# A change to a kernel

A Trainium2 kernel in raw Bass. Each change is traced through the code before it is run; then its result is given, and at the end why.

## The inputs

From the reference program:

~~~python
D_MODEL = 1024
BATCH = 1
SEQ = 256
DEPTH = 1
POOL_WIDTH = D_MODEL // 2
POOL_WINDOWS = (2, 4, 8, 16)
POOL_GROUPS = len(POOL_WINDOWS)
POOL_GC = POOL_WIDTH // POOL_GROUPS
HEAD_DIM = 64
ATTN_HEADS = (D_MODEL // 2) // HEAD_DIM
ATTN_WIDTH = ATTN_HEADS * HEAD_DIM
MOBA_BLOCK = 256
MOBA_TOPK = 3
QUERY_CHUNK = 64
ROPE_THETA = 500000.0
ROT_DIM = HEAD_DIM // 4
N_BRANCH = 2
IN_WIDTH = 2 * POOL_WIDTH + 4 * ATTN_WIDTH + N_BRANCH * D_MODEL
EPS = 1e-6
D_MIX = D_MODEL
RET_HEADS = 4
RET_DK = 128
RET_DV = 128
RET_CHUNK = 128
NSA_HEADS = 8
NSA_KV_GROUPS = 2
NSA_HPG = NSA_HEADS // NSA_KV_GROUPS
NSA_DH = 64
CMP_LEN = 32
CMP_STRIDE = 16
CMP_HID = 256
SEL_BLOCK = 64
SEL_TOPN = 16
WINDOW = 512
Q_BLOCK = 128
FORCED_SCORE = 1e9
ROPE_THETA_2 = 10000.0
PEER_HEADS = 8
PEER_NKEYS = 128
PEER_EXPERTS = PEER_NKEYS * PEER_NKEYS
PEER_TOPK = 16
PEER_DQ = 256
PEER_DHALF = PEER_DQ // 2
PEER_TOK_BLOCK = 128
NORM_EPS = 1e-6
KV_COLS = NSA_KV_GROUPS * NSA_DH
def setup_inputs(seed=0):
    out = dict(first_inputs(seed))
    for name, value in second_inputs(seed + 1).items():
        if name != "x":
            out[name + "_2"] = value
    return out
def setup_inputs(seed=0):
    import zlib
    import numpy as np
    out = dict(_drawn_inputs(seed))
    spreads = {}
    factors = {'b_ada': 8.0,
     'g_norm': 5.375,
     'pool_scale': 4.367,
     'b_ada_2': 3.038,
     'g_norm_mix_2': 7.641,
     'pe_cmp_k_2': 8.0,
     'pe_cmp_v_2': 7.079,
     'w_cmp_k1_2': 3.254,
     'b_cmp_k1_2': 8.0,
     'w_cmp_k2_2': 3.15,
     'b_cmp_v1_2': 40.959,
     'g_norm_ffn_2': 6.717,
     'g_norm_final_2': 7.839}
    for name, (base, spread) in spreads.items():
        noise = np.random.default_rng([zlib.crc32(name.encode()), seed]).standard_normal(out[name].shape)
        drawn = base * np.exp(spread * noise) if base else spread * noise
        out[name] = __import__('jax').numpy.asarray(drawn.astype(out[name].dtype))
    for name, factor in factors.items():
        out[name] = (out[name] * factor).astype(out[name].dtype)
    return out
~~~

## The kernel

This version passes the check below. Parts that the changes do not touch are left out, as marked.

~~~python
from contextlib import ExitStack
import numpy as np
import concourse.bass as bass
from concourse import mybir
F32 = mybir.dt.float32
F32R = mybir.dt.float32r
U32 = mybir.dt.uint32
ALU = mybir.AluOpType
ACT = mybir.ActivationFunctionType
AX = mybir.AxisListType.X
P = 128
T = 256
NT = T // P
D = 1024
C = D // P
EPS = 1e-6
ROOT_D = 32.0
PANEL = C * 512
SLOTS = 4
H = 8
NEG = -1e30
LOWEST = -3e38
NCMP = 15
# ... lines 24 to 29 stand in the diff
REP = P // FEW
NB = TD // BATCH
J0 = 44
STAGE = 8
ROW_BUFFERS = 6
TAKE = 8
SUM_COLUMN = [8 + 7 * k // 4 for k in range(FEW)]
EARLY_ROW = [100 + 2 * k for k in range(ROW_BUFFERS)]
ROW_COLUMN = [SUM_COLUMN[k] + 1 for k in range(FEW - ROW_BUFFERS)]
TAKE_COLUMN = [1 + k // 2 for k in range(TAKE)]
TAKE_COLUMN += [SUM_COLUMN[TAKE * (k // TAKE - 1)] + 1 + k % TAKE for k in range(TAKE, FEW)]
FOLD_COLUMN = 122
LATE_ORDER = [(1, 0), (1, 1), (0, 0), (0, 1)]
TAIL_ROWS = [(0, 0, FEW, 0), (0, FEW, 0, 1), (1, 0, 0, 0), (1, FEW, FEW, 1)]
LAST_BATCH = P - 4
GATE_LOAD = [10 + 16 * k for k in range(4)]
GATE_SUM = [20 + 16 * k for k in range(4)]
GATE_ROW = [48, 80]
GATE_ADD = [54, 86]
UP_SPLIT = 4
GS_GROUP = 2
POOL_UP = []
DVE_UP = list(range(P))
# ... lines 53 to 62 left out
STREAM += [("in2", 5, PANEL, "pe"), ("in2b", None, C * 280, "pe"), ("in2", 4, PANEL, "pe"),
# ... lines 64 to 80 left out
def ada_after(order, done):
    out = []
    while done[0] < len(ADA) and ADA[done[0]] < order:
        out.append(ADA[done[0]])
        done[0] += 1
    return out
def steps():
# ... lines 88 to 147 left out
    out.extend(("sum", last, c) for c in range(4, C))
# ... lines 149 to 237 left out
HIGH_AT = [("hT3", 0), ("G", 14336), ("G", 7168), ("hT3", 0), ("G", 14336), ("G", 7168), ("G", 12288)]
HIGH_AT += [(("hT3", 0), ("G", 14336), ("G", 2048))[k % 3] for k in range(13)]
HIGH_AT += [("ring", 1536), ("hT3", 0), ("G", 9216), ("ring", 1536)]
HIGH_AT += [("hT3", 0), ("G", 7168), ("ring", 1536), ("G", 12288)]
HIGH_AT += [("G", 2048), ("G", 7168), ("G", 12800), ("ring", 1536), ("G", 5120), ("ring", 5632)]
HIGH_AT += [("G", 2048), ("G", 7168), ("ring", 1536), ("hT3", 0), ("G", 7168), ("ring", 1536), ("hT3", 0), ("G", 7168)]
HIGH_AT += [("G", 2048), ("G", 5120), ("hT3", 0), ("ring", 5632)]
# ... lines 245 to 292 left out
    pack = lambda xs: np.ascontiguousarray(np.concatenate([np.asarray(x, f) for _, x in xs], 1))
    offsets = {}
    for xs in (parts, keep):
        at = 0
        for name, x in xs:
            offsets[name] = (at, x.shape[1])
            at += x.shape[1]
    return pack(parts), pack(keep), np.ascontiguousarray(band.reshape(P, -1), dtype=f), offsets
def program(nc, d, out):
    offsets = d["offsets"]
    with ExitStack() as ctx:
        address = {}
        def sb(name, cols):
            address[name] = (nc.sbuf_base + 31) // 32 * 32
            return ctx.enter_context(nc.sbuf_tensor(name, [P, cols], F32))
        sem = lambda name: ctx.enter_context(nc.semaphore(name))
        G = sb("G", P * T)
        ring = sb("ring", (RAW + 2 * SPLIT) * D)
        x = sb("x", NT * D)
        hT3 = sb("hT3", C * T)
        rows = sb("rows", 3 * D)
        gateA, gfin, gateB = (rows[:, k * D:(k + 1) * D] for k in range(3))
        n_tab, n_keep = d["tab"].shape[1], d["keep"].shape[1]
# ... lines 316 to 321 stand in the diff
        gs_r = over("gs_r", "x", 0, 2 * GS_GROUP * (2 * TD + FEW))
        wq_high_r = over("wq_high_r", "G", TMP + 9216, 3 * HALF)
        wq_low_r = over("wq_low_r", "G", 0, TMP)
        places = {place: over(f"{place[0]}_{place[1]}_r", place[0], place[1] + (TMP if place[0] == "G" else 0), HALF)
                  for place in dict.fromkeys(HIGH_AT + SPLIT_ROWS)}
# ... lines 327 to 333 stand in the diff
            if len(dims) == 1:
                return v
            names = "abcd"[:len(dims)]
            sizes = {names[k]: dims[k] for k in range(1, len(dims))}
            return v.rearrange(f"p ({' '.join(names)}) -> p {' '.join(names)}", **sizes)
        def table(name, *dims):
            at, n = offsets[name]
            return view(keep if name in ("ident", "iota", "ones", "lane") else tab, at, *(dims or (n,)))
        slot = [view(G, k * PANEL, PANEL) for k in range(SLOTS)]
        tmp = lambda off, *dims: view(G, TMP + off, *dims)
        rtm = lambda off, *dims: view(ring, off, *dims)
        ident, ones = table("ident"), table("ones")
        rope1 = table("rope1", 2, NT, 8)
        ropeR = table("ropeR", 2, NT, 64)
        ropeN = table("ropeN", 2, NT, 32)
        decay = table("decay", 4, 3 * P)
        mask = table("mask")
        cmpadd, cmpok = table("cmpadd", NT, NCMP), table("cmpok", NT, NCMP)
        acc = [view(tab, n_tab + 512 * k, 512) for k in range(2)]
        gate2 = view(tab, offsets["decay"][0], D)
        xv = view(x, 0, NT, D)
        hT = [tmp(0, C, T), tmp(0, C, T), tmp(5120, C, T)]
        x0_high, x0_low = (view(places[p], 0, C, T) for p in SPLIT_ROWS[:2])
        x1_high, x1_low = (view(places[p], 0, C, T) for p in (("ring", 3584), ("G", 0)))
        up_high = [view(places["ring", 5632], 1024 * k, 4, T) for k in range(2)]
        up_rows_low = [view(places["G", 0], 1024 * k, 4, T) for k in range(2)]
        mT_high = [view(places[p], 0, C, T) for p in (("G", 5120), ("ring", 3584))]
        mT_low = [view(places[p], 0, C, T) for p in (("ring", 5632), ("G", 0))]
        xn = [tmp(12288, NT, D), tmp(9216, NT, D), tmp(9216, NT, D)]
        row = view(G, TMP + 2048, 512)[0:1, :]
# ... lines 364 to 371 left out
        pbuf = [rtm(384 * k, 384) for k in range(2)] + [rows[:, 0:384]]
# ... lines 373 to 380 left out
        kv_twice = view(hT3, 0, 4, NT, 2 * P)
# ... lines 382 to 394 left out
        def col(*dims):
            n = int(np.prod(dims))
            v = view(small, s_at[0], *dims)
# ... lines 398 to 417 left out
        v16, i16u = tmp(8192, NT, 16, K16), tmp(8704, NT, 16, K16)
        cand = tmp(9728, H, K16, K16)
        eq = tmp(11776, H, K16, K16)
        tv = tmp(13824, H, K16)
        tju = tmp(13952, H, K16)
        taf = tmp(14208, 2, H, K16)
        sel3 = tmp(14464, 3, NT, P)
        sm8 = tmp(15232, H)
        stage = tmp(15360, 2, STAGE, FEW)
        row_buffer = [tmp(8192 + k * D, D) for k in range(ROW_BUFFERS)]
        few = tmp(14336, D)
        flat = view(tab, 6 * BATCH * P, P)
        row_id, z_id, row_w, row_z = (view(tab, 6 * BATCH * P + P + FEW * k, FEW) for k in range(4))
        O1 = [view(hot_r, 512 * k, BATCH, P) for k in range(2)]
        O2 = [view(hot_r, 1024 + 1024 * k, BATCH, 2, P) for k in range(2)]
        picks = view(x, D, 2, T)
        w_low = [view(x, 512 * k, BATCH, P) for k in range(2)]
        w_both = view(w_both_r, 0, 2, T)
        gate_half = view(tab, 0, 4, 512)
        gate_acc = [view(tab, 2048 + 512 * k, 512) for k in range(2)]
        gs = [view(gs_r, GS_GROUP * (2 * TD + FEW) * k, GS_GROUP, 2 * TD + FEW) for k in range(2)]
        raw = view(ring, 0, RAW, D)
# ... lines 440 to 445 stand in the diff
        z_few = nc.dram_tensor("z_few", (P, P, FEW), F32, kind="Internal").ap()
        z_cells = z_few.rearrange("i j (f o) -> (i j f) o", o=1)
        up_rows = d["up"].rearrange("j i d -> (j i) d")
        iota = table("iota")
        pair = [None] + [ctx.enter_context(nc.psum_tensor(f"banks{2 * b}", [P, 1024], F32)) for b in (1, 2)]
        ps = [ctx.enter_context(nc.psum_tensor(f"bank{b}", [P, 512], F32)) for b in (0, 1, 6, 7)]
        ps = ps[0:2] + [pair[1 + b // 2][:, (b % 2) * 512:(b % 2) * 512 + 512] for b in range(4)] + ps[2:4]
        wpair = [view(pair[1 + b], 0, BATCH, 2, P) for b in range(2)]
        row_sum = pair[1][:, :]
        full = [sem(f"bank{b}_full") for b in range(6)]
        freed = [sem(f"bank{b}_freed") for b in range(6)]
        panel_in = [[sem(f"panel_in{k}_{half}") for half in range(2)] for k in range(SLOTS)]
        first_in = sem("first_in")
        row_full, row_copied, row_cols, start_cols = sem("row_full"), sem("row_copied"), sem("row_cols"), sem("start_cols")
        squares = sem("squares")
        x_turned = sem("x_turned")
        x_added, xg_ready, squares_b = sem("x_added"), sem("xg_ready"), sem("squares_b")
        consts_in, tables_in, band_in = sem("consts_in"), sem("tables_in"), sem("band_in")
        gateA_in, w2_in = sem("gateA_in"), sem("w2_in")
        x_in, twice_ready = sem("x_in"), sem("twice_ready")
        acc_ready = sem("acc_ready")
        dve_chain = sem("dve_chain")
        var_ready, rstd_ready, xn_ready = sem("var_ready"), sem("rstd_ready"), sem("xn_ready")
        c2_exp, half_set = sem("c2_exp"), sem("half_set")
        mod_ready = sem("mod_ready")
        smax, sexp, snorm = sem("smax"), sem("sexp"), sem("snorm")
        pv_done = sem("pv_done")
        o_freed, ret_merged, stats_done = sem("o_freed"), sem("ret_merged"), sem("stats_done")
        y_ready, y_pool_ready = sem("y_ready"), sem("y_pool_ready")
        merged_ready = sem("merged_ready")
        x_ready, kc_cleared, ret_normed = sem("x_ready"), sem("kc_cleared"), sem("ret_normed")
        blk_ready, cmp_ready, cmpe, cmpp = sem("blk_ready"), sem("cmp_ready"), sem("cmpe"), sem("cmpp")
        ret_copied = sem("ret_copied")
        ret_p, ret_done, gn_var, gn_rstd = sem("ret_p"), sem("ret_done"), sem("gn_var"), sem("gn_rstd")
        sel_ready = sem("sel_ready")
        wexp, wexp_in = sem("wexp"), sem("wexp_in")
        selT_full = sem("selT_full")
        raw_in = [sem(f"raw_in{k}") for k in range(RAW)]
        high_ready, low_ready = sem("high_ready"), sem("low_ready")
        up_low_dve, up_low_pool = sem("up_low_dve"), sem("up_low_pool")
# ... lines 486 to 491 stand in the diff
        split_high, split_low, split_low_dve, split_part = (sem(f"split_{k}") for k in ("high", "low", "low_dve", "part"))
        up_high_ready, m_high_ready = sem("up_high_ready"), sem("m_high_ready")
        x1_high_ready, x1_low_ready = sem("x1_high_ready"), sem("x1_low_ready")
        h_high_ready, h_low_ready = sem("h_high_ready"), sem("h_low_ready")
        col_done, gelu_done = sem("col_done"), sem("gelu_done")
        picks_copied, w_added, w_low_copied = sem("picks_copied"), sem("w_added"), sem("w_low_copied")
        x_saved, x_reloaded = sem("x_saved"), sem("x_reloaded")
        hot_ready, w_full = sem("hot_ready"), sem("w_full")
        w_done, w_copied, z_done = sem("w_done"), sem("w_copied"), sem("z_done")
        gs_high, gs_low = sem("gs_high"), sem("gs_low")
        gate_in, gate_step, gate_full = sem("gate_in"), sem("gate_step"), sem("gate_full")
        sum_done, gated, y2_ready, squares2 = sem("sum_done"), sem("gated"), sem("y2_ready"), sem("squares2")
        out_ready, stored = sem("out_ready"), sem("stored")
        ring_free = sem("ring_free")
        def head_buffer(hh):
            return hh % 2 if hh < H else hh % 3
        def bank_to_fill(eng, s):
            b, _, before, _ = USE[s]
            if before:
                eng.wait_ge(freed[b], before)
            return ps[b]
        def bank_full(ins, s):
# ... lines 514 to 550 left out
        def unit_views(k):
            n, half = UNITS[k]
            at = (n % SLOTS) * PANEL
            if STREAM[n][0] in ("poolup", "attnup"):
                cols = slice(half * 512, (half + 1) * 512)
                raw_half, low = (view(v, at, 4, D)[:, :, cols] for v in (G, wq_low_r))
                words = HALF
            else:
                words = STREAM[n][2] // 2
                raw_half, low = (view(v, at + half * words, 4, words // 4) for v in (G, wq_low_r))
            high = view(places[HIGH_AT[k]], 0, 4, words // 4)
# ... lines 562 to 576 left out
        def wq_half(h):
# ... lines 578 to 580 left out
            high = view(wq_high_r, ((h + 1) % 3) * HALF, HALF)
            return n, slot[n % SLOTS][:, part], high, view(wq_low_r, at, HALF)
        def with_weights(j):
            return BATCH * sum(column < j for column in KEEP_COLUMN)
        def late_columns(j):
            return sum(with_weights(k) > 0 for k in range(j + 1))
# ... lines 587 to 597 left out
        def _(sp):
# ... lines 599 to 625 left out
            for n in range(RAW, 2 * P):
# ... lines 627 to 632 left out
                if RAW + STAGE - 1 <= n < P + RAW and (n - RAW + 1) % STAGE == 0:
                    m = (n - RAW + 1) // STAGE - 1
                    sp.wait_ge(gelu_done, STAGE * (m + 1))
                    sp.dma_start(z_few[:, m * STAGE:(m + 1) * STAGE, :], stage[:, m % 2]).then_inc(z_stored[m % 2], 16)
# ... lines 637 to 644 left out
            sp.wait_ge(col_done, P + 64)
# ... lines 646 to 657 left out
        def _(pool):
# ... lines 659 to 699 left out
            def take(k):
                m = k // TAKE
                if k == 0:
                    for half in range(2):
                        pool.wait_ge(z_stored[half], 16 * (P // STAGE // 2))
# ... lines 705 to 728 left out
        def _(act):
# ... lines 730 to 734 left out
            for t in range(NT):
                nc.scalar.activation(xn[0][:, t, :], xv[:, t, :], ACT.Copy, scale=rstd[:, t:t + 1]).then_inc(xn_ready, 1)
            act.wait_ge(row_full, 1)
            nc.scalar.activation(row, ps[6][0:1, :], ACT.Copy).then_inc(row_copied, 1)
# ... lines 739 to 747 left out
            def x0_high_part(t, half):
                evacuated(act, ("xT", 0, t, half))
                c, tok = slice(4 * half, 4 * half + 4), slice(t * P, (t + 1) * P)
                nc.scalar.activation(x0_high[:, c, tok], hT[0][:, c, tok], ACT.Copy).then_inc(x0_high_ready, 1)
            def unit_high(k):
# ... lines 753 to 763 left out
                nc.scalar.activation(high, raw_half, ACT.Copy).then_inc(split_high, 1)
            def expert_high(n):
                act.wait_ge(raw_in[n % RAW], 16 * (n // RAW + 1))
                nc.scalar.activation(split_parts(n)[:, 0, :], raw[:, n % RAW, :], ACT.Copy).then_inc(high_ready, 1)
            def query_high(h):
# ... lines 769 to 775 left out
                nc.scalar.activation(high, raw_half, ACT.Copy).then_inc(wq_high, 1)
            for s in STEPS:
# ... lines 778 to 781 left out
                elif kind == "xT" and s[1] > 0:
# ... lines 783 to 786 left out
                    dst, ready = (x1_high, x1_high_ready) if b == 1 else (h_high, h_high_ready)
# ... lines 788 to 809 left out
                elif kind == "xout":
                    act.wait_ge(rstd_ready, 3)
                    for t in range(NT):
                        nc.scalar.activation(xv[:, t, :], xg[:, t, :], ACT.Copy, scale=r_pair[:, t, 0:1]).then_inc(x_ready, 1)
                elif kind == "twice":
                    k, which = s[1], (0, 1, 2, 4)[(2, 0, 1, 3)[s[1]]]
                    for t in range(NT):
# ... lines 817 to 819 left out
                        nc.scalar.activation(dst, src.unsqueeze(2).to_broadcast([P, 2, 2, 64]), ACT.Copy).then_inc(twice_ready, 1)
                elif kind == "proj":
# ... lines 822 to 824 left out
                    elif name == "in1" and i in (4, 0):
                        src = bank_read(act, s)
                        dst = v_nat if i == 4 else u_nat
                        bank_free(nc.scalar.activation(dst[:, t, :], src[:, :], ACT.Copy), s)
                    elif name == "in1" and i in (5, 1):
# ... lines 830 to 832 left out
                        bank_free(nc.scalar.activation(z[:, t, :], src[:, :], ACT.Copy, scale=0.5), s)
# ... lines 834 to 840 left out
                    elif name == "in2" and i == 2:
                        src = bank_read(act, s)
                        bank_free(nc.scalar.activation(v_nat[:, t, :], src[:, :], ACT.Copy), s)
                    elif name == "in2" and i == 3:
                        src = bank_read(act, s)
                        nc.scalar.activation(eza[:, t, :], src[:, :], ACT.Tanh, scale=0.5)
                        bank_free(nc.scalar.activation(za[:, t, :], src[:, :], ACT.Copy, scale=0.5), s)
                elif kind == "qkT" or kind == "rT":
                    src = bank_read(act, s)
                    dst = qkT[:, s[1], :, s[2] * P:(s[2] + 1) * P]
                    bank_free(nc.scalar.activation(dst, src[:, :].rearrange("p (c n) -> p c n", c=4), ACT.Copy), s)
                elif kind == "nqT":
                    src = bank_read(act, s)
                    dst = nqT[:, :, s[1] * P:(s[1] + 1) * P]
                    bank_free(nc.scalar.activation(dst, src[:, :].rearrange("p (c n) -> p c n", c=4), ACT.Copy), s)
                elif kind == "kvT":
                    src = bank_read(act, s)[:, :].rearrange("p (g n) -> p g n", g=2)
                    dst = kvT[:, s[1], :, :]
                    if s[1] < 2:
                        nc.scalar.activation(dst[0:64, :, :], src[0:64, :, :], ACT.Copy)
                        ins = nc.scalar.activation(dst[64:P, :, 0:T - 1], src[64:P, :, 1:T], ACT.Copy)
                    else:
                        ins = nc.scalar.activation(dst, src, ACT.Copy)
# ... lines 864 to 866 left out
                elif kind == "pT":
# ... lines 868 to 871 left out
                    bank_free(nc.scalar.activation(ptbuf[hh % 2], src[:, 0:384], ACT.Copy), s)
                elif kind == "poolT":
                    src = bank_read(act, s)
                    bank_free(nc.scalar.activation(dT[:, 2 * s[1]:2 * s[1] + 2, :],
                                                   src[:, :].rearrange("p (g n) -> p g n", g=2), ACT.Copy), s)
                elif kind in ("oT", "upT"):
                    src = bank_read(act, s)
                    dst = up_high[1 if kind == "oT" else 0][:, :, s[1] * P:(s[1] + 1) * P]
                    nc.scalar.activation(dst, src[:, :].rearrange("p (c n) -> p c n", c=4), ACT.Copy).then_inc(up_high_ready, 1)
                elif kind == "mT":
# ... lines 882 to 884 left out
                    nc.scalar.activation(dst, src[:, :].rearrange("p (c n) -> p c n", c=4), ACT.Copy).then_inc(m_high_ready, 1)
# ... lines 886 to 888 left out
                elif kind == "retC":
                    act.wait_ge(ret_done, 4)
                    for t in range(NT):
                        nc.scalar.activation(merged[1][:, t, 0:512], ps[4 + t][:, :], ACT.Copy).then_inc(ret_copied, 1)
                elif kind == "hid":
                    src = bank_read(act, s)[0:2 * NCMP, 0:2 * P].rearrange("p (c n) -> p c n", c=2)
                    bank_free(nc.scalar.activation(hid_nat[0:2 * NCMP, s[1]], src, ACT.Copy), s)
# ... lines 896 to 901 left out
                elif kind == "cmpK":
                    src = bank_read(act, s)
                    act.wait_ge(kc_cleared, 1)
                    for odd in range(2):
                        rows = slice(64 * odd, 64 * odd + 64)
                        ins = nc.scalar.activation(kcT[rows, :, odd, :],
                                                   src[rows, 0:30].rearrange("p (g n) -> p g n", g=2), ACT.Copy)
                    bank_free(ins, s)
                elif kind == "cmpV":
                    src = bank_read(act, s)
                    bank_free(nc.scalar.activation(vcomp[0:NCMP, :, :], src[0:NCMP, 0:128]
                                                   .rearrange("p (g e) -> p g e", g=2), ACT.Copy), s)
# ... lines 914 to 916 left out
                elif kind == "cmpT":
                    src = bank_read(act, s)
                    bank_free(nc.scalar.activation(pcT[:, s[1], :], src[:, 0:P], ACT.Copy), s)
                elif kind == "peerq":
                    if s[1] % 2 == 0 and s[1] < 6:
                        for h in (s[1] + 2, s[1] + 3):
                            query_high(h)
                    elif s[1] == 6:
                        for n in range(SPLIT):
                            expert_high(n)
                    src = bank_read(act, s)
                    bank_free(nc.scalar.activation(qpT[:, 2 * s[1]:2 * s[1] + 2, :],
                                                   src[:, :].rearrange("p (g n) -> p g n", g=2), ACT.Copy), s)
                elif kind == "peers":
                    src = bank_read(act, s)
                    t, part = divmod(s[1], 4)
                    bank_free(nc.scalar.activation(s_all[:, t, 4 * part:4 * part + 4, :],
                                                   src[:, :].rearrange("p (g n) -> p g n", g=4), ACT.Copy), s)
                if kind == "wout":
                    _, b, half, t = s
                    k, c = 4 * b + 2 * t + half, slice(half * 512, (half + 1) * 512)
                    act.wait_ge(x_added, k + 1)
                    ins = nc.scalar.activation(xn[1][:, t, c], xv[:, t, c], ACT.Square, accum_out=sqx[:, t, half:half + 1])
                    if b == 0:
                        act.wait_ge(xg_ready, k + 1)
                        ins = nc.scalar.activation(ps[4 + 2 * half + t][:, :], xg[:, t, c], ACT.Square, accum_out=sqg[:, t, half:half + 1])
                    ins.then_inc(squares_b, 1)
                if s == ("proj", "in2", 4, 1):
# ... lines 945 to 951 stand in the diff
                    nc.scalar.activation(zbuf[:, 0:done], src[:, 0:done], ACT.Gelu_apprx_tanh)
                if done < TD:
                    nc.scalar.activation(Gv[:, j, done:TD], src[:, done:TD], ACT.Gelu_apprx_tanh)
                if j % STAGE == 0 and m >= 2:
                    act.wait_ge(z_stored[m % 2], 16 * (m // 2))
                ins = nc.scalar.activation(stage[:, m % 2, j % STAGE, :], src[:, TD:T], ACT.Gelu_apprx_tanh)
                ins.then_inc(gelu_done, 1)
            def copy_low(m):
                act.wait_ge(w_full, m + 1)
                if m >= 2:
                    act.wait_ge(w_added, m - 1)
                nc.scalar.activation(w_low[m % 2], wpair[m % 2][:, :, 1, :], ACT.Copy).then_inc(w_low_copied, 1)
            def keep_weights(m):
                act.wait_ge(w_added, m + 1)
                lo = before_weights(m)
                src = wpair[m % 2][:, :, 0, :].rearrange("p t j -> p j t")
                nc.scalar.activation(Gv[:, lo:P, m * BATCH:(m + 1) * BATCH], src[:, lo:P, :], ACT.Copy).then_inc(w_copied, 1)
# ... lines 969 to 974 stand in the diff
                    act.wait_ge(x_saved, 16)
                    act.wait_ge(selT_full, 1)
                    nc.scalar.activation(w_both[:, 0, :], pick[2], ACT.Copy).then_inc(picks_copied, 1)
                    nc.scalar.activation(picks, ps[4][:, :].rearrange("p (r t) -> p r t", r=2), ACT.Copy).then_inc(picks_copied, 1)
                if j == J0 - 4:
                    act.wait_ge(wexp_in, 1)
                    nc.scalar.activation(sel3[:, 2], sel3[:, 2], ACT.Exp).then_inc(wexp, 1)
                    nc.scalar.activation(dummy[:, 2:3], ones[:, 0:1], ACT.Gelu_apprx_tanh)
                if j in BATCH_COLUMN:
                    copy_low(BATCH_COLUMN.index(j))
                if j in KEEP_COLUMN:
                    keep_weights(KEEP_COLUMN.index(j))
            act.wait_ge(w_done, NB)
            for n in range(P):
                if n < SPLIT:
                    act.wait_ge(col_done, P - SPLIT + n + 1)
                else:
                    act.wait_ge(col_done, P + max(n - UP_SPLIT + 1, 0))
                expert_high(P + n)
                if n % GS_GROUP == 0:
                    k, part = n // GS_GROUP, slice(n, n + GS_GROUP)
                    if k >= 2:
                        act.wait_ge(col_done, P + GS_GROUP * (k - 1))
                    if late_columns(n + GS_GROUP - 1):
                        act.wait_ge(z_done, late_columns(n + GS_GROUP - 1))
                    nc.scalar.activation(gs[k % 2][:, :, 0:TD], Gv[:, part, :], ACT.Copy)
                    nc.scalar.activation(gs[k % 2][:, :, TD:TD + FEW], Gv[:, part, 0:FEW], ACT.Copy).then_inc(gs_high, 1)
            act.wait_ge(few_added, 2)
            for half in range(2):
                c = slice(half * 512, (half + 1) * 512)
                act.wait_ge(sum_done, half + 1)
                nc.scalar.activation(few[0:FEW, c], ps[6 + half][FEW:P, :], ACT.Copy).then_inc(few_moved, 1)
# ... lines 1007 to 1012 left out
        def _(pe_):
# ... lines 1014 to 1029 left out
            def make_row():
                w = slot[ROWS[0] % SLOTS].rearrange("p (c n) -> p c n", c=C)
                for half in range(2):
                    wait_panel(pe_, ROWS[0], (half,))
                    for c in range(4 * half, 4 * half + 4):
                        ins = mm(ps[6][0:1, :], c1[:, c:c + 1], w[:, c, :], start=(c == 0), stop=(c == C - 1))
# ... lines 1036 to 1060 left out
            def products(k, outs, x_high, x_low, chunk, x_ready, thirds=(0, 1, 2)):
                _, w_high, w_low = unit_views(k)
                begins, ends = chunk == 0, UNIT_END[k] in STEPS
                if 0 in thirds:
                    pe_.wait_ge(split_high, k + 1)
                    x_ready(0)
                    for o, tok, _ in outs:
                        for c in range(4):
                            mm(o, x_high[:, chunk + c, tok], w_high[:, c, :], start=(begins and c == 0), stop=False,
                               skip_group_check=True)
                if 1 in thirds:
                    x_ready(1)
                    for o, tok, _ in outs:
                        for c in range(4):
                            mm(o, x_low[:, chunk + c, tok], w_high[:, c, :], start=False, stop=False, skip_group_check=True)
# ... lines 1076 to 1078 left out
                for o, tok, step in outs:
                    for c in range(4):
                        ins = mm(o, x_high[:, chunk + c, tok], w_low[:, c, :], start=False, stop=(ends and c == 3),
                                 skip_group_check=True)
# ... lines 1083 to 1086 left out
            def row_high(units, o, tok, x_high, x_ready):
                for k in units:
# ... lines 1089 to 1092 left out
                    for c in range(4):
                        mm(o, x_high[:, 4 * half + c, tok], w_high[:, c, :], start=(half == 0 and c == 0), stop=False,
                           skip_group_check=True)
                    wait_low(pe_, k)
                    for c in range(4):
                        mm(o, x_high[:, 4 * half + c, tok], w_low[:, c, :], start=False, stop=False, skip_group_check=True)
            def row_low(units, o, tok, x_low, x_ready):
                for k in units:
# ... lines 1101 to 1103 left out
                    for c in range(4):
                        ins = mm(o, x_low[:, 4 * half + c, tok], w_high[:, c, :], start=False, stop=(half == 1 and c == 3),
                                 skip_group_check=True)
# ... lines 1107 to 1118 left out
            for s in STEPS:
# ... lines 1120 to 1230 left out
                elif kind == "pv":
# ... lines 1232 to 1247 left out
                    mm(ps[6][:, cols], pt[:, 0:P], v[0], start=first, stop=last, skip_group_check=True)
                    mm(ps[7][:, cols], pt[:, P:2 * P], v[0], start=first, stop=False, skip_group_check=True)
                    mm(ps[7][:, cols], pt[:, 2 * P:3 * P], v[1], start=False, stop=last, skip_group_check=True)\
                        .then_inc(pv_done, 1)
                elif kind == "poolT":
# ... lines 1253 to 1258 left out
                    for k in range(2):
                        g = 2 * half + k
                        mm(bank[:, k * T:(k + 1) * T], u_nat[:, 0, g * P:(g + 1) * P], band[:, 0, g, :],
                           start=True, stop=False, skip_group_check=True)
                        ins = mm(bank[:, k * T + P:(k + 1) * T], u_nat[:, 1, g * P:(g + 1) * P], band[:, 1, g, P:T],
                                 start=False, stop=True, skip_group_check=True)
# ... lines 1265 to 1381 left out
                elif kind == "retO":
# ... lines 1383 to 1389 left out
                    mm(ps[4][:, c], r[:, 0:P], v_nat[:, 0, c], start=True, stop=True, skip_group_check=True)
                    mm(ps[5][:, c], r[:, P:T], v_nat[:, 0, c], start=True, stop=False, skip_group_check=True)
                    mm(ps[5][:, c], r[:, T:3 * P], v_nat[:, 1, c], start=False, stop=True, skip_group_check=True)\
# ... lines 1393 to 1398 left out
                elif kind == "cmpO":
# ... lines 1400 to 1402 left out
                    mm(ps[6 + t][:, :], pcT[:, t, :], vbd.rearrange("p h e -> p (h e)"), start=False, stop=False,
                       skip_group_check=True)
                elif kind == "peerq":
# ... lines 1406 to 1410 left out
                    for half in range(2):
# ... lines 1412 to 1416 left out
                        for g, (o, q) in enumerate(outs):
                            for c in range(4):
                                mm(o, high[:, c, q], h_high[:, 4 * half + c, :], start=(half == 0 and c == 0 and g % 2 == 0),
                                   stop=False, skip_group_check=True)
                        pe_.wait_ge(wq_low, h + 1)
                        for o, q in outs:
                            for c in range(4):
                                mm(o, low[:, c, q], h_high[:, 4 * half + c, :], start=False, stop=False, skip_group_check=True)
                        pe_.wait_ge(h_low_ready, 1 + half)
                        for g, (o, q) in enumerate(outs):
                            for c in range(4):
                                ins = mm(o, high[:, c, q], h_low[:, 4 * half + c, :], start=False, stop=(half == 1 and c == 3),
                                         skip_group_check=True)
                            if half == 1 and g % 2 == 1:
                                bank_full(ins, ("peerq", k + g // 2))
                            elif g == 3:
                                ins.then_inc(wq_done, 1)
                elif kind == "peers":
                    t, part = divmod(s[1], 4)
                    w = wait_panel(pe_, AT[("subkeys", None)])[:, 0:2048].rearrange("p (g n) -> p g n", g=16)
                    bank = bank_to_fill(pe_, s)
                    for g in range(4):
                        if t == 0 and g % 2 == 0:
                            evacuated(pe_, ("peerq", 2 * part + g // 2))
                        ins = mm(bank[:, g * P:(g + 1) * P], qpT[:, 4 * part + g, t * P:(t + 1) * P], w[:, 4 * part + g, :],
                                 start=True, stop=True)
                    bank_full(ins, s)
            for b in range(6):
                pe_.wait_ge(freed[b], freed_count[b])
            pe_.wait_ge(o_freed, 4)
            def down(j):
                w = [wsplit[:, j % SPLIT, part, :].rearrange("p (c i) -> p c i", c=C) for part in range(2)]
# ... lines 1449 to 1461 stand in the diff
                if m >= 2:
                    pe_.wait_ge(w_done, m - 1)
                    pe_.wait_ge(w_copied, m - 1)
                for t in range(BATCH):
                    ins = mm(wpair[m % 2][:, t, :, :], O1[m % 2][:, t, :], O2[m % 2][:, t, :, :], start=True, stop=True)
                ins.then_inc(w_full, 1)
            pe_.wait_ge(h_high_ready, 1)
            pe_.wait_ge(h_low_ready, 1)
            for j in range(P):
                if j == J0 - 2:
                    pe_.wait_ge(sel_ready, 1)
                    for k in range(3):
                        for t in range(NT):
                            ins = nc.tensor.transpose(pick[k][:, t * P:(t + 1) * P], sel3[:, k, t, :], ident)
                    ins.then_inc(selT_full, 1)
                down(j)
                if j in BATCH_COLUMN:
                    weights(BATCH_COLUMN.index(j))
            def up_parts(n):
                g, w = gs[n // GS_GROUP % 2][:, n % GS_GROUP, :], split_parts(P + n)
                first, both, first_low = g[:, FEW:TD], g[:, TD:TD + 2 * FEW], g[:, TD + 2 * FEW:2 * TD + FEW]
                halves = [(half, slice(half * 512, (half + 1) * 512)) for half in range(2)]
                return first, both, first_low, w, halves
            def up(n):
# ... lines 1486 to 1488 left out
                for half, cols in halves:
                    mm(ps[4 + half][:, :], first, w[:, 0, cols], start=(n == 0), stop=False, skip_group_check=True)
# ... lines 1491 to 1493 left out
                for half, cols in halves:
                    mm(ps[6 + half][:, :], both, w[:, 0, cols], start=(n == 0), stop=False, skip_group_check=True)
                for half, cols in halves:
                    mm(ps[4 + half][:, :], first_low, w[:, 0, cols], start=False, stop=False, skip_group_check=True)
                wait_up_low(pe_, n)
                for half, cols in halves:
                    mm(ps[4 + half][:, :], first, w[:, 1, cols], start=False, stop=False, skip_group_check=True)
                for half, cols in halves:
                    ins = mm(ps[6 + half][:, :], both, w[:, 1, cols], start=False, stop=False, skip_group_check=True)
                ins.then_inc(col_done, 1)
# ... lines 1504 to 1507 left out
            def last_up(n):
# ... lines 1509 to 1513 left out
                for half, cols in halves:
                    mm(ps[6 + half][:, :], both, w[:, 0, cols], start=False, stop=False, skip_group_check=True)
                    mm(ps[6 + half][:, :], both, w[:, 1, cols], start=False, stop=True, skip_group_check=True).then_inc(sum_done, 1)
                for half, cols in halves:
                    mm(ps[4 + half][:, :], first, w[:, 0, cols], start=False, stop=False, skip_group_check=True)
                    mm(ps[4 + half][:, :], first_low, w[:, 0, cols], start=False, stop=False, skip_group_check=True)
                    mm(ps[4 + half][:, :], first, w[:, 1, cols], start=False, stop=True, skip_group_check=True).then_inc(sum_done, 1)
# ... lines 1521 to 1524 left out
        def _(dve):
# ... lines 1526 to 1563 left out
            def ada(s):
# ... lines 1565 to 1572 left out
                for c in range(C):
                    sum_step(n, k, c, part, a)
            def sum_step(n, k, c, part, a):
                w = wait_panel(dve, n, (2 * c // C,)).rearrange("p (c n) -> p c n", c=C)
# ... lines 1577 to 1579 left out
                else:
                    ins = stt(out=a if c == C - 1 else part, in0=w[:, c, :], scalar=cc[:, c:c + 1], in1=part,
                              op0=ALU.mult, op1=ALU.add)
                if c < C - 1:
# ... lines 1584 to 1678 left out
            for s in STEPS:
# ... lines 1680 to 1745 left out
                elif kind == "sum":
# ... lines 1747 to 1751 left out
                    if c == C - 1:
# ... lines 1753 to 1918 left out
            for half in range(2):
# ... lines 1920 to 1923 left out
                tt(h_low[:, c, :], hT[2][:, c, :], h_high[:, c, :].bitcast(F32), ALU.subtract).then_inc(h_low_ready, 1)
# ... lines 1925 to 1928 left out
            def top16(*several):
                done = [0] * len(several)
                for step in range(5):
                    lo = slice(0, 8) if step < 3 else slice(8, 16)
                    for k, (values, best, where) in enumerate(several):
                        if step:
                            dve.wait_ge(dve_chain, done[k])
# ... lines 1936 to 1941 left out
                        done[k] = mark(ins)
                dve.wait_ge(dve_chain, done[-1])
# ... lines 1944 to 2002 left out
                              in1=w_both[:, :, tok:tok + 1].bitcast(F32).to_broadcast([P, 2, P]), op0=ALU.is_equal, op1=ALU.mult)
                ins.then_inc(hot_ready, 1)
            def add_low(m):
                dve.wait_ge(w_low_copied, m + 1)
                high = wpair[m % 2][:, :, 0, :]
                tt(high, high, w_low[m % 2], ALU.add).then_inc(w_added, 1)
            def weigh(m):
                dve.wait_ge(w_copied, m + 1)
                hi = before_weights(m)
                g = Gv[:, 0:hi, m * BATCH:(m + 1) * BATCH]
                tt(g, wpair[m % 2][:, :, 0, :].rearrange("p t j -> p j t")[:, 0:hi, :], g, ALU.mult).then_inc(w_done, 1)
            def gate_sum(step):
                c, k = step % C, step // C
                w, scale = gate_half[:, c % 4, :], sc2[:, c:c + 1]
                if step % 4 == 0:
                    dve.wait_ge(gate_in, 16 * (step // 4 + 1))
                if c == 0:
                    ts(gate_acc[k], w, scale, None, ALU.mult).then_inc(gate_step, 1)
                else:
                    dve.wait_ge(gate_step, step)
                    stt(out=gate_acc[k], in0=w, scalar=scale, in1=gate_acc[k], op0=ALU.mult, op1=ALU.add).then_inc(gate_step, 1)
            def weigh_late(j):
# ... lines 2025 to 2041 stand in the diff
                    part = slice(k, k + TAKE)
                    dve.wait_ge(z_taken[m % 2], 16 * TAKE * (m // 2 + 1))
                    dve.wait_ge(few_named, 3 * REP)
                    tt(row_w[:, part], row_w[:, part], row_z[:, part], ALU.mult).then_inc(few_weighed, 1)
                    dve.wait_ge(few_weighed, m + 1)
                dve.wait_ge(row_fetched[b], 16 * (k // ROW_BUFFERS + 1))
                if k == 0:
                    ins = ts(row_sum, row_buffer[b], row_w[:, 0:1], None, ALU.mult)
                else:
                    dve.wait_ge(row_used, k)
                    ins = stt(out=row_sum, in0=row_buffer[b], scalar=row_w[:, k:k + 1], in1=row_sum, op0=ALU.mult, op1=ALU.add)
                ins.then_inc(row_used, 1)
            for n in range(P):
                if n % GS_GROUP == 0:
                    k = n // GS_GROUP
                    g = gs[k % 2]
                    dve.wait_ge(gs_high, k + 1)
                    tt(g[:, :, TD + FEW:2 * TD + FEW], Gv[:, n:n + GS_GROUP, :], g[:, :, 0:TD].bitcast(F32), ALU.subtract)\
                        .then_inc(gs_low, 1)
                if n in DVE_UP:
                    w = split_parts(P + n)
                    dve.wait_ge(high_ready, P + n + 1)
                    tt(w[:, 1, :], raw[:, n % RAW, :], w[:, 0, :].bitcast(F32), ALU.subtract).then_inc(up_low_dve, 1)
# ... lines 2065 to 2115 left out
def kernel(**inputs):
# ... lines 2117 to 2126 left out
    arrays = {
# ... lines 2128 to 2149 left out
        "down": a["peer_down_2"][0].reshape(P, P, C, P).transpose(1, 3, 2, 0).reshape(P, P, -1),
# ... lines 2151 to 2162 left out
~~~

## The check

Each version is built for the chip and then run in the instruction-level simulator with its race detector on. The run must end, and the outputs must be finite and agree with the reference within bounds. A version can fail by a data race, a semaphore race, a deadlock, NaN or inf, wrong values, a read of memory that it has not written, or a refusal by the build. The simulator fills memory that was never written with NaN and refuses most reads of bytes that still belong to an earlier tile.

## Change 1, to the kernel above

~~~diff
--- before.py
+++ after.py
@@ -24,6 +24,7 @@
 K16 = 16
 RAW = 4
 SPLIT = 2
+JOINED = 46
 BATCH = 4
 FEW = 64
 TD = T - FEW
@@ -316,6 +317,7 @@
         tab = sb("tab", n_tab + 1024)
         keep = sb("keep", n_keep)
         small = sb("small", 744)
+        z_low = sb("z_low", T)[:, :]
         TMP = SLOTS * PANEL
         HALF = PANEL // 2
         over = lambda name, first, off, cols: nc.alloc_sbuf_tensor_at(name, [P, cols], F32R, offset=address[first] + 4 * off)
@@ -327,7 +329,8 @@
         w_both_r = over("w_both_r", "x", D + 2 * T, 2 * T)
         hot_r = over("hot_r", "tab", 0, 6 * BATCH * P)
         split_r = over("split_r", "ring", RAW * D, 2 * SPLIT * D)
-        h_high_r, h_low_r = over("h_high_r", "rows", 0, C * T), over("h_low_r", "hT3", 0, C * T)
+        h_both_r = over("h_both_r", "hT3", 0, 2 * C * T)
+        h_low_r, h_high_r = h_both_r[:, 0:C * T], h_both_r[:, C * T:2 * C * T]
         def view(tensor, off, *dims):
             n = int(np.prod(dims))
             v = tensor[:, off:off + n]
@@ -440,6 +443,7 @@
         wsplit = view(split_r, 0, SPLIT, 2, D)
         h_high = view(h_high_r, 0, C, T)
         h_low = view(h_low_r, 0, C, T)
+        h_both = view(h_both_r, 0, 2, C, T)
         up_split = [wsplit[:, 0], wsplit[:, 1], view(h_high_r, 0, 2, D), view(h_low_r, 0, 2, D)]
         x_back, gfin2, fin = view(G, 0, NT, D), view(G, 2 * D, D), view(G, 4 * D, NT, D)
         Gv = view(G, 0, P, TD)
@@ -486,6 +490,7 @@
         few_named, few_weighed, row_used = sem("few_named"), sem("few_weighed"), sem("row_used")
         row_fetched = [sem(f"row_fetched{k}") for k in range(ROW_BUFFERS)]
         z_stored, z_taken = ([sem(f"{name}{k}") for k in range(2)] for name in ("z_stored", "z_taken"))
+        z_low_moved, z_joined = sem("z_low_moved"), sem("z_joined")
         few_moved, few_added, gate_added = sem("few_moved"), sem("few_added"), sem("gate_added")
         wq_high, wq_low, wq_done = sem("wq_high"), sem("wq_low"), sem("wq_done")
         x0_high_ready, x0_low_ready = sem("x0_high_ready"), sem("x0_low_ready")
@@ -945,7 +950,9 @@
                     act.dma_start(w2k, d["w2k"]).then_inc(w2_in, 16)
                     act.dma_start(w2v, d["w2v"]).then_inc(w2_in, 16)
             def gelu(j):
-                src, done, m = ps[j % 2][:, 0:T], with_weights(j), j // STAGE
+                src, done, m = ps[j % 2][:, 0:T] if j < JOINED else ps[j % 2][:, T:2 * T], with_weights(j), j // STAGE
+                if j >= JOINED:
+                    act.wait_ge(z_joined, j - JOINED + 1)
                 if done:
                     if with_weights(j - 1):
                         act.wait_ge(z_done, late_columns(j - 1))
@@ -969,6 +976,10 @@
             nc.scalar.activation(dummy[:, 3:4], ones[:, 0:1], ACT.Gelu_apprx_tanh)
             for j in range(P):
                 act.wait_ge(col_done, j + 1)
+                if j >= JOINED:
+                    if j > JOINED:
+                        act.wait_ge(z_joined, j - JOINED)
+                    nc.scalar.activation(z_low, ps[j % 2][:, 0:T], ACT.Copy).then_inc(z_low_moved, 1)
                 expert_high(j + SPLIT) if j + SPLIT < P else None
                 gelu(j)
                 if j == J0 - 2:
@@ -1449,13 +1460,16 @@
                 if j >= 2:
                     pe_.wait_ge(gelu_done, j - 1)
                 pe_.wait_ge(high_ready, j + 1)
-                o = ps[j % 2][:, 0:T]
+                o = ps[j % 2][:, 0:T] if j < JOINED else ps[j % 2][:, T:2 * T]
                 for c in range(C):
-                    mm(o, w[0][:, c, :], h_high[:, c, :], start=(c == 0), stop=False)
-                    mm(o, w[0][:, c, :], h_low[:, c, :], start=False, stop=False)
+                    if j < JOINED:
+                        mm(o, w[0][:, c, :], h_high[:, c, :], start=(c == 0), stop=False)
+                        mm(o, w[0][:, c, :], h_low[:, c, :], start=False, stop=False)
+                    else:
+                        mm(ps[j % 2][:, :], w[0][:, c, :], h_both[:, :, c, :], start=(c == 0), stop=False, skip_group_check=True)
                 pe_.wait_ge(low_ready, j + 1)
                 for c in range(C):
-                    ins = mm(o, w[1][:, c, :], h_high[:, c, :], start=False, stop=(c == C - 1))
+                    ins = mm(o, w[1][:, c, :], h_high[:, c, :], start=False, stop=(c == C - 1), skip_group_check=(j >= JOINED))
                 ins.then_inc(col_done, 1)
             def weights(m):
                 pe_.wait_ge(hot_ready, m + 1)
@@ -2025,17 +2039,24 @@
                 dve.wait_ge(gelu_done, j + 1)
                 g = Gv[:, j, 0:with_weights(j)]
                 tt(g, zbuf[:, 0:with_weights(j)], g, ALU.mult).then_inc(z_done, 1)
+            def join(j):
+                dve.wait_ge(col_done, j + 1)
+                dve.wait_ge(z_low_moved, j - JOINED + 1)
+                z = ps[j % 2][:, T:2 * T]
+                tt(z, z, z_low, ALU.add).then_inc(z_joined, 1)
             for m in range(2):
                 build(m)
             for j in range(J0, P):
-                if with_weights(j):
-                    weigh_late(j)
+                if j >= JOINED:
+                    join(j)
                 if j in BATCH_COLUMN:
                     add_low(BATCH_COLUMN.index(j))
                 if j in KEEP_COLUMN:
                     weigh(KEEP_COLUMN.index(j))
                 if j in BATCH_COLUMN and BATCH_COLUMN.index(j) + 2 < NB:
                     build(BATCH_COLUMN.index(j) + 2)
+                if with_weights(j):
+                    weigh_late(j)
             def add_row(k):
                 b, m = k % ROW_BUFFERS, k // TAKE
                 if k % TAKE == 0:
~~~

### Trace

1. The hunks in order.
- `JOINED = 46`: a new constant.
- `z_low = sb("z_low", T)`: a new fp32 SBUF tensor, [128, 256], 1024 bytes per partition.
- `h_both_r` lies over `hT3` offset 0 with 2·C·T = 4096 columns; `h_low_r` and `h_high_r` become its halves.
- `h_both`: a view [P, 2, C, T].
- New semaphores `z_low_moved`, `z_joined`.
- `gelu(j)`: for j ≥ 46 it reads `ps[j % 2][:, T:2 * T]` after `z_joined ≥ j-45`.
- ACT column loop: for j ≥ 46, a copy of `ps[j % 2][:, 0:T]` into `z_low`.
- `down(j)`: for j ≥ 46, one matmul per chunk over the whole bank with `h_both[:, :, c, :]`; the `w[1]` matmuls go to columns 256:512.
- DVE: a new `join(j)`; `weigh_late(j)` moves from the head of the loop body to its end.

2. Addresses of the alias. `hT3` is 2048 fp32 = 8192 bytes per partition. That is a multiple of 32, so `address["rows"] = address["hT3"] + 8192`. Columns 0:2048 of `h_both_r` cover `hT3` (old `h_low_r`) and columns 2048:4096 cover `rows[0:2048]` (old `h_high_r`). Has either half moved? No, the bytes are the same as before. The writers `x1_high if b == 1 else h_high` on ACT and `tt(h_low[:, c, :], ...)` on DVE now write through the name `h_both_r`, and the PE reads use that name too. `up_split` is built from the slices: `view` slices them again and gets [P, 2, 1024] at the old addresses.

3. Space. Growth is 1024 bytes per partition, and the sizes of `tab` and `keep` are left out, so the total cannot be formed.

4. The new matmul. The moving operand `h_both[:, :, c, :]` is [128, 2, 256] with a step of 2048 elements inside a row of 4096. The step is under the row length and under the 16-bit limit. N = 512 fp32 fills one bank, which the Trainium skill's "PSUM — Partial Sum Buffer" gives as the limit for one matmul. Index 0 is low and index 1 is high, so columns 0:256 get w0·h_low and columns 256:512 get w0·h_high. `start=(c == 0)` clears the bank's bits, and that same matmul writes all 512 columns and sets them. The `w[1]` matmuls then accumulate w1·h_high onto 256:512. After `join`, 256:512 holds w0·h_high + w1·h_high + w0·h_low, the same three terms as for j < 46. At j = 46 and 47 the stale upper columns are overwritten by the start matmul.

5. Are both halves of `h_low` written before the joined read? The DVE writes them in `for half in range(2)`, and `peerq` on PE already waits `h_low_ready ≥ 1 + half` up to 2, before any `down`. Covered by that earlier wait on the same engine.

6. `z_low`, by hand.
- j = 46: ACT waits `col_done ≥ 47`, copies, and `z_low_moved` = 1. DVE waits `col_done ≥ 47` and `z_low_moved ≥ 1`, adds, and `z_joined` = 1.
- j = 47: ACT waits `z_joined ≥ 1` before overwriting `z_low`, so the read of j = 46 has finished.
- j = 90: the copy waits `z_joined ≥ 44` (join 89), `join` waits `z_low_moved ≥ 45`, and `gelu` waits `z_joined ≥ 45`.
- j = 127: the waits are 81, 82 and 82, and each semaphore reaches 82.

Each semaphore has one incrementing engine, and each increment sits on the producing instruction. `z_low` is written before its first read. The DVE loop starts at J0 = 44 ≤ 46, so every join is issued.

7. Bank `j % 2`, engine against engine. The order is PE writes, `col_done`, ACT copy, `z_low_moved`, DVE read and write, `z_joined`, ACT gelus, `gelu_done`, and then `down(j+2)` waits `gelu_done ≥ j+1`. Could the DVE touch the bank while ACT or PE does? The copy is complete before `join`, and the gelus start after it. `down(j+1)` uses the other bank, and `down(j+2)` is held by the last gelu, whose increment is unchanged. No overlap remains.

8. Legality of `tt(z, z, z_low, ALU.add)`. It has one PSUM tensor input, one SBUF input and an fp32 PSUM output in exact place. This meets the one-PSUM-input rule of the same PSUM page, and `add_low` has this form. The ACT copy reads PSUM and writes fp32 SBUF, which is legal.

9. Deadlock through the moved `weigh_late`. The definitions of `BATCH_COLUMN` and `KEEP_COLUMN` are left out. Iteration j on ACT: copy(j), `expert_high`, `gelu(j)` (needs join(j) and weigh_late(j-1)), `copy_low(m)`, `keep_weights(m')`. Iteration j on DVE: join(j), `add_low(m)`, `weigh(m')`, `build`, `weigh_late(j)`.
- join(j) needs copy(j), which needs join(j-1) and `col_done`. Both come earlier.
- `add_low(m)` needs `copy_low(m)`, which follows `gelu(j)`; join(j) is already issued and weigh_late(j-1) closed the previous iteration.
- `copy_low(m)` needs `weights(m)` on PE after `down(j)`, and that needs `build(m)`, `weigh(m-2)` and `keep_weights(m-2)`, all from earlier columns as before.
- `keep_weights(m')` needs `add_low(m')`, which precedes `weigh(m')` on DVE.
- weigh_late(j) needs only `gelu_done ≥ j+1`.

The chain always points backwards.

10. The new coupling of ACT to DVE progress. `gelu(46)` now needs the DVE inside its loop. What does the DVE need before that? `build(0)` and `build(1)` use `picks` and `w_both`; ACT copies `picks` and `w_both[:, 0, :]` at j = 42; the exp is at j = 40 and the transposes at PE j = 42, all below 46. The printed ACT loop already ties `copy_low` and `keep_weights` to DVE progress through `w_added`. Does `down(j)` need DVE work through `low_ready`? No printed DVE line in this loop increments it, and its producer is left out. It follows `high_ready`, which ACT raises for j+2 ahead of `gelu(j)`.

11. Accesses lost by the reorder. Before, `weigh(m)` at column j followed `weigh_late(j)` wherever `with_weights(j)` is not 0, and `weigh_late(j)` carries `gelu_done ≥ j+1`. Does `weigh` still see the gelu writes to `Gv[:, 0:hi, ...]`? It waits `w_copied ≥ m+1`, raised by `keep_weights(m)`, which ACT issues after `gelu(j)` on its FIFO queue. Independently, join(j) waits for copy(j), issued after `gelu(j-1)`. As a check on ranges: `with_weights(j)` counts keeps at columns below j, so weigh_late(j) touches `Gv[:, j, 0:done]`, while `weigh` at column j touches the batch starting at `done`. These columns are disjoint. `zbuf` keeps its `z_done` wait in `gelu`, and the count of `z_done` increments is unchanged. The final weigh_late(127) still precedes the DVE up loop. For j = 44 and 45, which have no join, any `weigh` still has `w_copied`.

12. Weighing. No fault is certain on the printed lines. The residual risks are the space total, and the order of `weigh` behind gelu writes now resting on `w_copied` and `z_low_moved` rather than on `gelu_done`. The riskiest new access is the in-place DVE add on bank `j % 2` between two ACT reads. It is closed on one side by `dve.wait_ge(z_low_moved, j - JOINED + 1)` and on the other by `act.wait_ge(z_joined, j - JOINED + 1)`. The version is expected to pass.

Verdict before the run: it passes the check (chance of passing: 77 in 100).

### Result

The version passed the check. It also gave the right result on a Trainium2 chip.

## Why change 1 passed

A near version read memory that it had not written, or went out of bounds:

~~~text
RuntimeError: Attempt to read data for sbuf tensor h_both_r_69 (id: 35) accessed memory that's potentially conflicting with
  - h_high_r_67 (line 323, 
~~~

From that version to this one (the hunks that bear on the fault; 5 others are left out):

~~~diff
--- before.py
+++ after.py
@@ -330,5 +330,6 @@
         hot_r = over("hot_r", "tab", 0, 6 * BATCH * P)
         split_r = over("split_r", "ring", RAW * D, 2 * SPLIT * D)
-        h_high_r, h_low_r = over("h_high_r", "rows", 0, C * T), over("h_low_r", "hT3", 0, C * T)
+        h_both_r = over("h_both_r", "hT3", 0, 2 * C * T)
+        h_low_r, h_high_r = h_both_r[:, 0:C * T], h_both_r[:, C * T:2 * C * T]
         def view(tensor, off, *dims):
             n = int(np.prod(dims))
@@ -443,5 +444,5 @@
         h_high = view(h_high_r, 0, C, T)
         h_low = view(h_low_r, 0, C, T)
-        h_both = view(over("h_both_r", "hT3", 0, 2 * C * T), 0, 2, C, T)
+        h_both = view(h_both_r, 0, 2, C, T)
         up_split = [wsplit[:, 0], wsplit[:, 1], view(h_high_r, 0, 2, D), view(h_low_r, 0, 2, D)]
         x_back, gfin2, fin = view(G, 0, NT, D), view(G, 2 * D, D), view(G, 4 * D, NT, D)
~~~

The weakest place is the joined moving operand in `down(j)`: `h_both[:, :, c, :]` reads 2 × 256 columns that span the bytes of `hT3` and `rows[0:2048]`. The simulator refuses most reads of bytes that still belong to another tensor, this matmul's read among them, so the writers and this reader must go through one tensor. The line `h_low_r, h_high_r = h_both_r[:, 0:C * T], h_both_r[:, C * T:2 * C * T]` makes them do so: the ACT write to `h_high` and the DVE `tt(h_low[:, c, :], ...)` both go through `h_both_r`.

The near version kept `over("h_high_r", "rows", 0, C * T)` and `over("h_low_r", "hT3", 0, C * T)` as tensors of their own and made `h_both` from a third `over("h_both_r", ...)` on the same bytes. No printed line wrote through that name. The message names the pair: a read of `h_both_r_69` conflicting with `h_high_r_67`, and is cut off there. The reader is likely the first joined matmul in `down(j)`; the message does not name the instruction, and the near version's `JOINED` is not printed. The rule comes from the message. The addresses are the same in both versions (`hT3` is 8192 bytes, `rows` follows directly), so on a chip that read would likely have found the right bytes; not run.

The trace in hindsight. Step 2 decided it: it placed both halves at their old addresses, then checked that the ACT and DVE writers and the PE reader all use the name `h_both_r`, the point on which the near version stopped. Step 12 ranked the in-place add on bank `j % 2` as riskiest and left the alias out. Step 3 could not form the space total; steps 9 to 11 rested on left-out lines (`BATCH_COLUMN`, `KEEP_COLUMN`, the producer of `low_ready`). The pass settles that `z_low` fits, that the moved `weigh_late` closes no cycle, and that the race detector accepts `weigh` behind `w_copied`.

To carry over. When one operand is widened to span two buffers that were written under separate `over(...)` names, check that the writers are redefined as slices of the wide tensor. Equal addresses under a new name do not satisfy the simulator's ownership check.
